# A change to a kernel

A Trainium2 kernel in raw Bass. Each change is traced through the code before it is run; then its result is given, and at the end why.

## The inputs

From the reference program:

~~~python
D_MODEL = 1024
BATCH = 1
SEQ = 256
DEPTH = 2
ATT_HEADS = 8
ATT_QK_DIM = 64
ATT_V_DIM = 2 * ATT_QK_DIM
ATT_QK_WIDTH = ATT_HEADS * 2 * ATT_QK_DIM
ATT_WIDTH = ATT_HEADS * ATT_V_DIM
Q_BLOCK = 128
ROPE_THETA = 10000.0
LAMBDA_STD = 0.1
CONV_WIDTH = D_MODEL
CONV_TAPS = 31
CONV_LN_EPS = 1e-5
RWKV_WIDTH = D_MODEL
RWKV_HEAD_DIM = 64
RWKV_HEADS = RWKV_WIDTH // RWKV_HEAD_DIM
DECAY_LORA = 64
AAA_LORA = 64
GATE_LORA = 128
RWKV_GN_EPS = 64e-5
ATT_IN = 2 * ATT_QK_WIDTH + ATT_WIDTH
CONV_IN = 2 * CONV_WIDTH
RWKV_IN = 3 * RWKV_WIDTH + DECAY_LORA + AAA_LORA + GATE_LORA
N_BRANCH = 3
GATE_IN = N_BRANCH * D_MODEL
C_IN = ATT_IN + CONV_IN + RWKV_IN + GATE_IN
PEER_HEADS = 8
PEER_TOPK = 16
N_KEYS = 128
N_EXPERTS = N_KEYS * N_KEYS
PEER_QUERY_DIM = 256
PEER_HALF = PEER_QUERY_DIM // 2
PEER_CHUNK = 128
NORM_EPS = 1e-6
MAX_POS_OFFSET = 4096
kernel_name = "hybrid_gated_diffattn_conformer_rwkv7_peer"
~~~

The reference program's inputs, by name, type and shape:

~~~text
x: float32 [1, 256, 1024]
c: float32 [1, 1024]
positions: int32 [1, 256]
w_ada: float32 [2, 1024, 6144]
b_ada: float32 [2, 6144]
norm1_g: float32 [2, 1024]
w_in: float32 [2, 1024, 11520]
lam_q1: float32 [2, 64]
lam_k1: float32 [2, 64]
lam_q2: float32 [2, 64]
lam_k2: float32 [2, 64]
att_head_g: float32 [2, 8, 128]
w_att_o: float32 [2, 1024, 1024]
conv_w: float32 [2, 31, 1024]
conv_b: float32 [2, 1024]
conv_ln_g: float32 [2, 1024]
conv_ln_b: float32 [2, 1024]
w_conv_o: float32 [2, 1024, 1024]
rwkv_mu: float32 [2, 3328]
rwkv_w0: float32 [2, 1024]
rwkv_w2: float32 [2, 64, 1024]
rwkv_a0: float32 [2, 1024]
rwkv_a2: float32 [2, 64, 1024]
rwkv_g2: float32 [2, 128, 1024]
rwkv_k_k: float32 [2, 1024]
rwkv_k_a: float32 [2, 1024]
rwkv_r_k: float32 [2, 16, 64]
rwkv_gn_g: float32 [2, 1024]
rwkv_gn_b: float32 [2, 1024]
w_rwkv_o: float32 [2, 1024, 1024]
w_out: float32 [2, 1024, 1024]
norm2_g: float32 [2, 1024]
peer_w_q: float32 [2, 1024, 2048]
peer_key1: float32 [2, 128, 128]
peer_key2: float32 [2, 128, 128]
peer_u: float32 [2, 16384, 1024]
peer_v: float32 [2, 16384, 1024]
final_g: float32 [1024]
~~~

## The kernel

This version passes the check below. Parts that the changes do not touch are left out, as marked.

~~~python
from contextlib import ExitStack
import concourse.bass as bass
from concourse import mybir
import numpy as np
P = 128
T = 256
D = 1024
KD = D // P
TT = T // P
DEPTH = 2
H = 8
RH = 16
HN = 64
TAPS = 31
KEYS = 128
EPS = 1e-6
LN_EPS = 1e-5
GN_EPS = 64e-5
DECAY = float(np.exp(-0.5))
N_ADA, N_Z, N_O = 6 * D // T, 45, 4
ADA = 0
Z = ADA + N_ADA
Z_CONV, Z_RWKV, Z_QK, Z_V, Z_GATE = Z, Z + 8, Z + 21, Z + 29, Z + 33
ATT_O = Z + N_Z
CONV_O = ATT_O + N_O
LORA = CONV_O + N_O
RWKV_O = LORA + 1
W_OUT = RWKV_O + N_O
W_Q = W_OUT + N_O
PEER = W_Q + H * 2 * P // T
CHUNKS = KEYS
BLOCKS = PEER + CHUNKS
SLOTS = 4
BLK = KD * T
PRM = {}
# ... lines 36 to 39 left out
    PRM[_name] = (_n, _n + _w)
    _n += _w
N_PRM = _n
CST = {}
# ... lines 44 to 48 left out
N_CST = _n
LEVELS = 7
GRP = 8
def constants():
    c = np.zeros((P, N_CST), np.float32)
    def put(name, a):
        c[:, CST[name][0]:CST[name][1]] = a
    i, j = np.arange(P)[:, None], np.arange(P)[None, :]
    put("ident", i == j)
    put("ones", 1.0)
    put("head_ones", i // HN == j // HN)
    strict, incl = (i < j), (i <= j)
    put("pair_mask", np.concatenate([strict, incl, strict, incl], 1))
    levels = [((i // (2 * b) == j // (2 * b)) & (i // b % 2 == 0) & (j // b % 2 == 1)) for b in (1, 2, 4, 8, 16, 32, 64)]
    put("merge_mask", np.concatenate(levels, 1))
    put("causal", np.concatenate([np.zeros((P, P)), np.where(j <= i, 0.0, -3.0e38)], 1))
    put("iota", j + 0 * i)
    put("scan_keep", (np.arange(T)[None, :] % P != 0) + 0 * i)
    put("inv_freq", (np.float32(10000.0) ** (-(np.arange(32, dtype=np.float32)) / 32))[np.arange(P) % 32][:, None])
    put("eps", np.array([[EPS, LN_EPS, GN_EPS]]) + 0 * i)
    return c
def two_pi_parts():
    parts, rest = [], 2.0 * np.pi
    for bits in (7, 11, 30):
        e = 2.0 ** (np.floor(np.log2(rest)) - bits)
        p = np.floor(rest / e) * e
        parts.append(float(p))
        rest -= p
    return parts
class Chain:
    def __init__(self, eng, sem):
        self.eng, self.sem, self.n = eng, sem, 0
    def join(self, ins):
        self.n += 1
        ins.then_inc(self.sem, 1)
        self.eng.wait_ge(self.sem, self.n)
def build(nc, stream, prm_dram, cst_dram, pos_dram, c_dram, fg_dram, x_dram, out_dram, dbg=None):
    F32, F32R, I32, U32 = mybir.dt.float32, mybir.dt.float32r, mybir.dt.int32, mybir.dt.uint32
    ACT, ALU = mybir.ActivationFunctionType, mybir.AluOpType
    X = mybir.AxisListType.X
    with ExitStack() as ctx:
        def sb(name, shape, dt=F32):
            return ctx.enter_context(nc.sbuf_tensor(name, shape, dt))
        def sem(name):
            return ctx.enter_context(nc.semaphore(name))
        region_at = -(-nc.sbuf_base // 32) * 32
        R = sb("region", [P, 32768])
        ring = sb("ring", [P, SLOTS, BLK])
        xT = sb("xT", [P, KD, T])
        hT = sb("hT", [P, KD, T])
        cst = sb("cst", [P, N_CST])
        prm = sb("prm", [P, N_PRM])
# ... lines 101 to 107 left out
        small = sb("small", [P, 256])
        route = sb("route", [P, 3, T])
        ps = ctx.enter_context(nc.psum_tensor("ps", [P, 8, 512], F32))
        def K(name):
            return cst[:, CST[name][0]:CST[name][1]]
        def V(name, i=None):
            a, b = PRM[name]
            return prm[:, a:b] if i is None else prm[:, a + i:a + i + 1]
        def view(off, *shape):
            n = int(np.prod(shape))
            ap = R[:, off:off + n]
            if len(shape) == 1:
                return ap
            names = "abcd"[:len(shape)]
            return ap.rearrange(f"p ({' '.join(names)}) -> p {' '.join(names)}", **{k: s for k, s in zip(names, shape)})
        ident, ones, head_ones = K("ident"), K("ones"), K("head_ones")
# ... lines 124 to 143 left out
        AR = view(23040, KD, TT, 2, P)
# ... lines 145 to 152 left out
        XY = view(18944, GRP, 2, P)
# ... lines 154 to 157 left out
        smid = view(32256, 4, HN)
        sqx = view(0, KD, T)
        q2 = view(0, 16, T)
        scs = view(4096, 16, KEYS)
        wk = view(6144, 16, KEYS)
        cand = view(8192, H, 16, 16)
        cwk = view(10240, H, 16, 16)
        eq = view(12288, P, 16)
        tv = view(14336, 16, 16)
        ti = view(14592, 16, 16)
        tif = view(14848, 16, 16)
        top = view(15104, H, 16)
        seli = view(15232, H, 16)
        ab = view(15360, 2, P)
        abf = view(15616, 2, P)
        i12 = view(15872, 3, P)
        C = [view(16384 * tt, KEYS, P) for tt in range(TT)]
        hot = sb("hot", [P, 2, 8, P])
        act_s = hot[:, 0, :, :].rearrange("p a c -> p (a c)").rearrange("p (n t) -> p n t", n=4)
        act_w = hot[:, 1, :, :].rearrange("p a c -> p (a c)").rearrange("p (n t) -> p n t", n=4)
        def peer(name, off, *shape, dt=F32R):
            return nc.alloc_sbuf_tensor_at(name, [P, *shape], dt, offset=region_at + 4 * off)
        h_hi, h_lo = peer("h_hi", 0, KD, T), peer("h_lo", 2048, KD, T)
        u_hi, u_lo = peer("u_hi", 4096, 2, D), peer("u_lo", 6144, 2, D)
        v_hi, v_lo = peer("v_hi", 8192, 4, D), peer("v_lo", 12288, 4, D)
        w_hi, w_lo = peer("w_hi", 16384, 2, T), peer("w_lo", 16896, 2, T)
        c_row = peer("c_row", 17408, 4, T, dt=F32)
        gates_dram = nc.dram_tensor("gate_rows", (KEYS, P, T), F32, kind="Internal").ap()
# ... lines 186 to 188 left out
        stag = sb("stag", [P, 3, 16])
        zero = sb("zero", [P, P])
        landed = [sem(f"block_landed{s}") for s in range(SLOTS)]
        used = sem("block_used")
        bank_read = [sem(f"bank_read{b}") for b in range(4)]
# ... lines 194 to 196 left out
        names = ("squares", "sumsq", "root", "h_ready", "ada_sum", "zraw_read", "glu_ready", "rope_added",
# ... lines 198 to 202 left out
                 "red_mm", "kk_root", "zeroed", "lam_sum", "lam_exp",
                 "att_squares", "conv_act", "lora_act", "gn_squares", "ln_squares", "bonus_prod", "rwkv_out", "merged_ready", "normed",
                 "ln_affine", "decay_sums", "decays", "centred", "top_shifted", "top_exp", "route_ready", "staged",
                 "c_silu", "row_hot", "pool_steps", "gates_stored", "u_hi", "u_lo", "v_hi", "w_raw", "w_hi", "w_split", "mixed", "h_split")
        S = {n: sem(n) for n in names}
        layer_done, layer_go, seen = sem("layer_done"), sem("layer_go"), sem("layer_seen")
        cst_in, first, stored, dbg_s = sem("cst_landed"), sem("first_steps"), sem("stored"), sem("dbg_s")
# ... lines 210 to 213 left out
        def gi(n):
            return n - Z if n < LORA else n - Z - 1
        def bank(n):
            return gi(n) % 4
        def bank_wait(eng, n):
            if gi(n) // 4:
                eng.wait_ge(bank_read[bank(n)], gi(n) // 4)
        def was_read(eng, n):
            eng.wait_ge(bank_read[bank(n)], gi(n) // 4 + 1)
        def pair(n):
            return ps[:, bank(n), :].rearrange("p (a t) -> p a t", a=2)
        def gate_blocks(u, place):
            if place == 0:
                return [Z_GATE + (u if u < 4 else 4 + 2 * (u - 4))]
            return [Z_GATE + 5 + 2 * (u - 4)] if u >= 4 else []
        class Stages:
            def __init__(self, eng):
                self.eng, self.k = eng, 0
            def meet(self):
                self.k += 1
                self.eng.drain().then_inc(stage, 1)
                self.eng.wait_ge(stage, 4 * self.k)
        def layer_end(eng, l, clears=False):
            if not clears:
                eng.drain().then_inc(layer_done, 1)
                eng.wait_ge(layer_go, l + 1)
                eng.sem_inc(seen, 1)
            else:
                eng.drain()
                eng.wait_ge(layer_done, l * 4 + 4)
                eng.sem_inc(seen, 1)
                for s in cleared:
                    eng.sem_clear(s)
                eng.sem_inc(layer_go, 1)
# ... lines 248 to 270 left out
        def _(pe):
            mm = nc.tensor.matmul
            def arrived(n):
                pe.wait_ge(landed[n % SLOTS], 16 * (n // SLOTS + 1))
            def project(n, src, token_major=False):
                arrived(n)
                bank_wait(pe, n)
                w, o = blk[n % SLOTS], pair(n)
                for a in range(2):
                    for k in range(KD):
                        if token_major:
                            ins = mm(o[:, a, :], src[:, k, a * P:(a + 1) * P], w[:, k, :], start=k == 0, stop=k == KD - 1)
                        else:
                            ins = mm(o[:, a, :], w[:, k, a * P:(a + 1) * P], src[:, k, :], start=k == 0, stop=k == KD - 1)
                ins.then_inc(used, 1)
            def norm_sum(count):
                pe.wait_ge(S["squares"], count)
                for k in range(KD):
                    ins = mm(ps[:, 4, 0:T], ones, sqx[:, k, :], start=k == 0, stop=k == KD - 1)
                ins.then_inc(S["sumsq"], 1)
            def head_sums(src, w):
                for k in range(KD):
                    ins = mm(ps[:, 4 + k // 2, (k % 2) * T:(k % 2 + 1) * T], w, src[:, k, :], start=True, stop=True)
                ins.then_inc(S["red_mm"], 1)
            def total_sum(src):
                for k in range(KD):
                    ins = mm(ps[:, 4, 0:T], ones, src[:, k, :], start=k == 0, stop=k == KD - 1)
                ins.then_inc(S["red_mm"], 1)
            pe.wait_ge(cst_in, 64)
            with pe.Fori(0, DEPTH) as l:
# ... lines 301 to 454 left out
                st.meet()
                norm_sum(2)
                pe.wait_ge(S["h_ready"], 2)
                for n in range(W_Q, PEER):
                    project(n, hT)
                st.meet()
                for tt in range(TT):
                    if tt:
                        pe.wait_ge(S["key_read"], 1)
                    for i in range(16):
                        kT = prm[:, PRM["keys"][0] + (i % 2) * KEYS:PRM["keys"][0] + (i % 2 + 1) * KEYS]
                        ins = mm(ps[:, 4 + i // 4, (i % 4) * P:(i % 4 + 1) * P], q2[:, i, tt * P:(tt + 1) * P], kT, start=True, stop=True)
                    ins.then_inc(S["key_mm"], 1)
                for tt in range(TT):
                    pe.wait_ge(S["route_ready"], tt + 1)
                    if tt:
                        pe.wait_ge(S["route_copied"], 1)
                    for i in range(3):
                        ins = nc.tensor.transpose(ps[:, 0, i * P:(i + 1) * P], i12[:, i, :], ident)
                    ins.then_inc(S["route_T"], 1)
                st.meet()
                with pe.Fori(0, T // 16) as g:
                    for q in range(4):
                        pe.wait_ge(S["hot_ready"], g * 4 + (q + 1))
                        pe.wait_ge(S["row_hot"], g * 4 + (q + 2))
                        pe.wait_ge(S["gates_copied"], g * 4 + (q + 1))
                        for t in range(4):
# ... lines 482 to 485 left out
                for b in range(4):
                    mm(ps[:, 4 + b, :], zero[:, :], K("pair_mask"), start=True, stop=False, skip_group_check=True)
                pe.wait_ge(S["h_split"], 1)
                def scores(c, g=0):
                    pe.wait_ge(S["u_lo"], 4 * g + (c + 1))
                    if c >= 4:
                        pe.wait_ge(S["s_gelu"], 4 * g + (c - 3))
                    for k in range(KD):
                        uh, ul = (u[:, c % 2, k * P:(k + 1) * P] for u in (u_hi, u_lo))
                        for i, (x, y) in enumerate(((uh, h_hi), (uh, h_lo), (ul, h_hi))):
                            ins = mm(ps[:, c % 4, 0:T], x, y[:, k, :], start=k == 0 and i == 0, stop=k == KD - 1 and i == 2)
                    ins.then_inc(S["s_ready"], 1)
                def mix(c, g=0):
                    pe.wait_ge(used, 4 * g + (PEER + c + 1))
                    pe.wait_ge(S["w_split"], 4 * g + (c + 1))
                    for k in range(KD):
                        vh, vl = (v[:, c % 4, k * P:(k + 1) * P] for v in (v_hi, v_lo))
                        for x, y in ((vh, w_hi), (vh, w_lo), (vl, w_hi)):
                            ins = mm(ps[:, 4 + k // 2, (k % 2) * T:(k % 2 + 1) * T], x, y[:, c % 2, :],
                                     start=False, stop=False, skip_group_check=True)
                    ins.then_inc(S["mixed"], 1)
# ... lines 507 to 524 left out
        def _(act):
            A = nc.scalar.activation
            def norm_root(count):
                A(sqx, xT[:, :, :], ACT.Square).then_inc(S["squares"], 1)
                act.wait_ge(S["sumsq"], count)
                A(rstd[:, :], ps[:, 4, 0:T], ACT.Sqrt, bias=eps[0], scale=1.0 / D).then_inc(S["root"], 1)
# ... lines 531 to 534 left out
            with act.Fori(0, DEPTH) as l:
# ... lines 536 to 560 left out
                def gate(n):
                    i = n - Z_GATE
                    act.wait_ge(used, n + 1)
                    A(gates[:, 2 * i:2 * i + 2, :], pair(n), ACT.Sigmoid).then_inc(bank_read[bank(n)], 1)
# ... lines 565 to 625 left out
                for g in range(4):
# ... lines 627 to 631 left out
                    for tt in range(TT):
                        e = g * TT + tt
                        act.wait_ge(S["rhs_mm"], e + 1)
                        A(rhs_u[:, 0:4, :], ps[:, 6, 0:T].rearrange("p (s i) -> p s i", s=4), ACT.Copy).then_inc(S["rhs_copied"], 1)
                        act.wait_ge(S["u_mm"], e + 1)
                        A(uu[:, 0:4, :], ps[:, 7, 0:T].rearrange("p (s i) -> p s i", s=4), ACT.Copy).then_inc(S["u_copied"], 1)
                        act.wait_ge(S["y_mm"], e + 1)
                        A(yT[:, 2 * g:2 * g + 2, tt * P:(tt + 1) * P], ps[:, 6, 0:T].rearrange("p (s q) -> p s q", s=2),
                          ACT.Copy).then_inc(S["y_copied"], 1)
                st.meet()
                act.wait_ge(S["centred"], 1)
# ... lines 643 to 645 left out
                    .then_inc(S["root"], 1)
                st.meet()
                norm_root(2)
                for i in range(8):
                    n = W_Q + i
                    act.wait_ge(used, n + 1)
                    A(q2[:, 2 * i:2 * i + 2, :], pair(n), ACT.Copy).then_inc(bank_read[bank(n)], 1)
                st.meet()
                for tt in range(TT):
                    act.wait_ge(S["key_mm"], tt + 1)
                    if tt:
                        act.wait_ge(S["route_ready"], 1)
                    A(scs, ps[:, 4:8, :].rearrange("p b (a t) -> p (b a) t", a=4), ACT.Copy).then_inc(S["key_read"], 1)
                    act.wait_ge(S["top_shifted"], tt + 1)
                    A(top, top, ACT.Exp).then_inc(S["top_exp"], 1)
                    act.wait_ge(S["route_T"], tt + 1)
                    A(route[:, :, tt * P:(tt + 1) * P], ps[:, 0, 0:3 * P].rearrange("p (i t) -> p i t", i=3), ACT.Copy)\
                        .then_inc(S["route_copied"], 1)
                st.meet()
                act.sem_inc(S["gates_copied"], 4)
                for tt in range(TT):
# ... lines 667 to 669 left out
                            A(C[tt][:, :, bass.ds(g * 16 + 4 * q, 4)], ps[:, q, :].rearrange("p (t i) -> p i t", t=4), ACT.Copy)\
                                .then_inc(S["gates_copied"], 1)
                    act.wait_ge(S["gates_copied"], 4 + P // 4 * (tt + 1))
                    act.dma_start(gates_dram[:, :, tt * P:(tt + 1) * P].rearrange("i p t -> p i t"), C[tt]).then_inc(S["gates_stored"], 16)
                act.wait_ge(S["gates_stored"], 32)
                st.meet()
                for c in range(2):
                    act.dma_start(c_row[:, c, :], gates_dram[c]).then_inc(row_in[c], 16)
                def split_hi(c, which, g=0):
                    slot = (PEER + c) % SLOTS
                    if which == "u":
                        act.wait_ge(landed[slot], 16 * g + 16 * ((PEER + c) // SLOTS + 1))
                        if c >= 2:
                            act.wait_ge(S["s_ready"], 4 * g + (c - 1))
                        A(u_hi[:, c % 2, :], ring[:, slot, 0:D], ACT.Copy).then_inc(S["u_hi"], 1)
                    else:
                        if c >= 4:
                            act.wait_ge(S["mixed"], 4 * g + (c - 3))
                        A(v_hi[:, c % 4, :], ring[:, slot, D:], ACT.Copy).then_inc(S["v_hi"], 1)
                def gelu(c, g=0, more=True):
                    if c >= 2:
                        act.wait_ge(S["w_split"], 4 * g + (c - 1))
                    if more:
                        i = (c + 2) % 4
                        act.dma_start(c_row[:, i, :], gates_dram[4 * g + (c + 2)]).then_inc(row_in[i], 16)
                    act.wait_ge(S["s_ready"], 4 * g + (c + 1))
                    A(act_s[:, c % 4, :], ps[:, c % 4, 0:T], ACT.Gelu).then_inc(S["s_gelu"], 1)
                def act_step(i, g=0):
                    if i + 1 >= 0:
                        gelu(i + 1, g, more=i + 3 < CHUNKS)
                    if i + 3 < CHUNKS:
                        split_hi(i + 3, "u", g)
                    if 0 <= i + 2 < CHUNKS:
                        split_hi(i + 2, "v", g)
                for i in range(-3, 2):
                    act_step(i)
                with act.Fori(0, CHUNKS // 4 - 2) as g:
                    for i in range(2, 6):
                        act_step(i, g)
                for i in range(CHUNKS - 6, CHUNKS - 1):
# ... lines 710 to 714 left out
        def _(dve):
            vec = nc.vector
            def modulate(which, shift, count, gains=None):
                dve.wait_ge(S["root"], count)
                ch.join(vec.reciprocal(rstd[:, :], rstd[:, :]))
                for k in range(KD):
                    g1 = gs[:, which, k:k + 1] if gains is None else gains[:, k:k + 1]
                    ins = vec.scalar_tensor_tensor(hT[:, k, :], xT[:, k, :], g1, rstd[:, :], ALU.mult, ALU.mult)
                if shift is None:
                    ins.then_inc(S["normed"], 1)
                    return
                ch.join(ins)
                for k in range(KD):
                    ins = vec.tensor_scalar(hT[:, k, :], hT[:, k, :], ada[:, shift + k:shift + k + 1], None, ALU.add)
                ins.then_inc(S["h_ready"], 1)
# ... lines 730 to 750 left out
            with dve.Fori(0, DEPTH) as l:
# ... lines 752 to 782 left out
                def taps(a, b):
                    for tap in range(a, b):
                        for k in range(KD):
                            if tap == 0:
                                ins = vec.tensor_scalar(cy[:, k, :], upad[:, k, 0:T], V("conv_w", k), V("conv_b", k), ALU.mult, ALU.add)
                            else:
                                ins = vec.scalar_tensor_tensor(cy[:, k, :], upad[:, k, tap:tap + T], V("conv_w", tap * KD + k),
                                                               cy[:, k, :], ALU.mult, ALU.add)
                        ch.join(ins)
# ... lines 792 to 966 left out
                for i in range(4):
                    n = RWKV_O + i
                    t = sg[:, 2 * i:2 * i + 2, :]
                    dve.wait_ge(used, n + 1)
                    vec.tensor_tensor(t, pair(n), gates[:, 16 + 2 * i:18 + 2 * i, :], ALU.mult).then_inc(bank_read[bank(n)], 1)
                    was_read(dve, n)
                    ins = vec.tensor_tensor(merged[:, 2 * i:2 * i + 2, :], merged[:, 2 * i:2 * i + 2, :], t, ALU.add)
                ins.then_inc(S["merged_ready"], 1)
                for i in range(4):
                    n = W_OUT + i
                    dve.wait_ge(used, n + 1)
                    for a in range(2):
                        k = 2 * i + a
                        ins = vec.scalar_tensor_tensor(xT[:, k, :], pair(n)[:, a, :], gate1[:, 0, k:k + 1], xT[:, k, :], ALU.mult, ALU.add)
                    ins.then_inc(bank_read[bank(n)], 1)
                st.meet()
                modulate(1, 24, 4)
                st.meet()
                for tt in range(TT):
                    dve.wait_ge(S["key_read"], tt + 1)
                    for i in range(16):
                        ins = vec.max(tv[:, i, 0:8], scs[:, i, :])
                    ch.join(ins)
                    tiu = ti.bitcast(U32)
                    for i in range(16):
                        vec.max_index(tiu[:, i, 0:8], tv[:, i, 0:8], scs[:, i, :])
                        ins = vec.match_replace(wk[:, i, :], tv[:, i, 0:8], scs[:, i, :], -3.0e38)
                    ch.join(ins)
                    for i in range(16):
                        ins = vec.max(tv[:, i, 8:16], wk[:, i, :])
                    ch.join(ins)
                    for i in range(16):
                        ins = vec.max_index(tiu[:, i, 8:16], tv[:, i, 8:16], wk[:, i, :])
                    ch.join(ins)
                    tvh = tv.rearrange("p (h c) k -> p h c k", c=2)
                    ch.join(vec.tensor_copy(tif, tiu))
                    for h in range(H):
                        ins = vec.tensor_tensor(cand[:, h, :, :], tvh[:, h, 0, :].rearrange("p (a o) -> p a o", o=1).broadcast_to([P, 16, 16]),
                                                tvh[:, h, 1, :].rearrange("p (o a) -> p o a", o=1).broadcast_to([P, 16, 16]), ALU.add)
                    ch.join(ins)
                    cf = cand.rearrange("p h a b -> p h (a b)")
                    wf = cwk.rearrange("p h a b -> p h (a b)")
                    selu = seli.bitcast(U32)
                    for h in range(H):
                        ins = vec.max(top[:, h, 0:8], cf[:, h, :])
                    ch.join(ins)
                    for h in range(H):
                        vec.max_index(selu[:, h, 0:8], top[:, h, 0:8], cf[:, h, :])
                        ins = vec.match_replace(wf[:, h, :], top[:, h, 0:8], cf[:, h, :], -3.0e38)
                    ch.join(ins)
                    for h in range(H):
                        ins = vec.max(top[:, h, 8:16], wf[:, h, :])
                    ch.join(ins)
                    for h in range(H):
                        ins = vec.max_index(selu[:, h, 8:16], top[:, h, 8:16], wf[:, h, :])
                    ch.join(ins)
                    ch.join(vec.tensor_copy(small[:, 40:48], top[:, :, 0]))
                    vec.tensor_tensor(top, top, small[:, 40:48].rearrange("p (h o) -> p h o", o=1).broadcast_to([P, H, 16]), ALU.subtract)\
                        .then_inc(S["top_shifted"], 1)
                    abu, sf = ab.bitcast(U32), selu.rearrange("p h k -> p (h k)")
                    vec.tensor_scalar(abu[:, 0, :], sf, 4, None, ALU.logical_shift_right)
                    ch.join(vec.tensor_scalar(abu[:, 1, :], sf, 15, None, ALU.bitwise_and))
                    ch.join(vec.tensor_copy(abf, abu))
                    if tt:
                        dve.wait_ge(S["route_T"], 1)
                    tih = tif.rearrange("p (h c) k -> p h c k", c=2)
                    for c in range(2):
                        io = K("iota")[:, 0:16].rearrange("p (o k) -> p o k", o=1).broadcast_to([P, P, 16])
                        ch.join(vec.tensor_tensor(eq, io, abf[:, c, :].rearrange("p (k o) -> p k o", o=1).broadcast_to([P, P, 16]), ALU.is_equal))
                        for h in range(H):
                            e8 = eq[:, 16 * h:16 * h + 16, :]
                            ins = vec.tensor_tensor(e8, e8, tih[:, h, c, :].rearrange("p (o k) -> p o k", o=1).broadcast_to([P, 16, 16]), ALU.mult)
                        ch.join(ins)
                        ch.join(vec.tensor_reduce(i12[:, c, :], eq, X, ALU.add))
                    dve.wait_ge(S["top_exp"], tt + 1)
                    ch.join(vec.tensor_reduce(small[:, 48:56], top, X, ALU.add))
                    ch.join(vec.reciprocal(small[:, 48:56], small[:, 48:56]))
                    vec.tensor_tensor(i12[:, 2, :].rearrange("p (h k) -> p h k", h=H), top,
                                      small[:, 48:56].rearrange("p (h o) -> p h o", o=1).broadcast_to([P, H, 16]), ALU.mult)\
                        .then_inc(S["route_ready"], 1)
                    dve.wait_ge(S["route_ready"], tt + 1)
                st.meet()
                with dve.Fori(0, T // 16) as g:
                    dve.wait_ge(S["row_hot"], g * 4 + 1)
                    vec.tensor_copy(stag[:, :, :], route[:, :, bass.ds(g * 16, 16)]).then_inc(S["staged"], 1)
                    dve.wait_ge(S["staged"], g + 1)
                    for q in range(4):
                        dve.wait_ge(S["gates_copied"], g * 4 + (q + 3))
                        for t in range(4):
                            u = 4 * q + t
                            s = u % 8
                            ins = vec.tensor_scalar(hot[:, 0, s, :], K("iota"), stag[:, 0, u:u + 1], stag[:, 2, u:u + 1],
                                                    ALU.is_equal, ALU.mult)
                        ins.then_inc(S["hot_ready"], 1)
                    dve.wait_ge(S["hot_ready"], g * 4 + 4)
                st.meet()
                ch.join(vec.tensor_copy(h_hi[:, :, :], hT[:, :, :]))
                vec.tensor_tensor(h_lo[:, :, :], hT[:, :, :], h_hi[:, :, :].bitcast(F32), ALU.subtract).then_inc(S["h_split"], 1)
                def split_lo(c, which, g=0):
                    slot = (PEER + c) % SLOTS
                    if which == "u":
                        dve.wait_ge(S["u_hi"], 4 * g + (c + 1))
                        vec.tensor_tensor(u_lo[:, c % 2, :], ring[:, slot, 0:D], u_hi[:, c % 2, :].bitcast(F32), ALU.subtract)\
                            .then_inc(S["u_lo"], 1)
                    else:
                        dve.wait_ge(S["v_hi"], 4 * g + (c + 1))
                        vec.tensor_tensor(v_lo[:, c % 4, :], ring[:, slot, D:], v_hi[:, c % 4, :].bitcast(F32), ALU.subtract)\
                            .then_inc(used, 1)
                def weigh(c, g=0):
                    dve.wait_ge(row_in[c % 4], 16 * g + 16 * (c // 4 + 1))
                    dve.wait_ge(S["s_gelu"], 4 * g + (c + 1))
                    w = act_w[:, c % 2, :]
                    vec.tensor_tensor(w, act_s[:, c % 4, :], c_row[:, c % 4, :], ALU.mult).then_inc(S["w_raw"], 1)
                    if c >= 2:
                        dve.wait_ge(S["mixed"], 4 * g + (c - 1))
                    dve.wait_ge(S["w_raw"], 4 * g + (c + 1))
                    vec.tensor_copy(w_hi[:, c % 2, :], w).then_inc(S["w_hi"], 1)
                    dve.wait_ge(S["w_hi"], 4 * g + (c + 1))
                    vec.tensor_tensor(w_lo[:, c % 2, :], w, w_hi[:, c % 2, :].bitcast(F32), ALU.subtract).then_inc(S["w_split"], 1)
                def dve_step(i, g=0):
                    if i + 1 >= 0:
                        weigh(i + 1, g)
                    if i + 3 < CHUNKS:
                        split_lo(i + 3, "u", g)
                    if 0 <= i + 2 < CHUNKS:
                        split_lo(i + 2, "v", g)
# ... lines 1093 to 1109 left out
        def _(pool):
            gp = nc.gpsimd
            with pool.Fori(0, DEPTH) as l:
# ... lines 1113 to 1123 left out
                for g in range(4):
                    pool.wait_ge(S["pairs_masked"], (g + 1) * GRP)
                    for lev in range(LEVELS):
                        lm = K("merge_mask")[:, lev * P:(lev + 1) * P].rearrange("p (o q) -> p o q", o=1).broadcast_to([P, 4, P])
                        for half in range(2):
# ... lines 1129 to 1132 left out
                                pool.wait_ge(S["dxy_added"], e - 1)
                            hs = slice(half * 4, half * 4 + 4)
                            gp.tensor_tensor(Ct[:, hs, :], Gm[:, hs, 0, :], lm, ALU.mult).then_inc(S["ct_ready"], 1)
                for _ in range(4):
                    st.meet()
                pool.sem_inc(S["row_hot"], 1)
                with pool.Fori(0, T // 16) as g:
                    for q in range(4):
# ... lines 1141 to 1143 left out
                        pool.sem_inc(S["pool_steps"], 1)
                        for t in range(4):
                            u = 4 * q + t
                            ins = gp.tensor_scalar(hot[:, 1, u % 8, :], K("iota"), stag[:, 1, u:u + 1], None, ALU.is_equal)
                        ins.then_inc(S["row_hot"], 1)
                for _ in range(2):
                    st.meet()
                layer_end(pool, l, clears=True)
def lay_out(inputs):
    f = lambda n: np.asarray(inputs[n])
    L = DEPTH
    stream = np.empty((L * BLOCKS, P, BLK), np.float32)
    def tiles(w):
        n = w.shape[1] // T
        return w.reshape(KD, P, n, T).transpose(2, 1, 0, 3).reshape(n, P, BLK)
# ... lines 1159 to 1170 left out
    prm = np.zeros((L, P, N_PRM), np.float32)
# ... lines 1172 to 1184 left out
        def put(name, a):
            prm[l, :, PRM[name][0]:PRM[name][1]] = a
# ... lines 1187 to 1206 left out
def kernel(**inputs):
    import concourse.bacc as _bacc
    from concourse.bass_utils import run_bass_kernel_spmd as _run
    nc = _bacc.Bacc("TRN2", target_bir_lowering=False, num_devices=1)
    arrays = lay_out(inputs)
    args = [nc.dram_tensor(f"in_{n}", a.shape, mybir.dt.from_np(a.dtype), kind="ExternalInput").ap() for n, a in arrays.items()]
    out = nc.dram_tensor("out", (P, KD, T), mybir.dt.float32, kind="ExternalOutput").ap()
    build(nc, *args, out)
    r = _run(nc, [{f"in_{n}": a for n, a in arrays.items()}], core_ids=[0])
    return np.ascontiguousarray(r.results[0]["out"].transpose(2, 1, 0).reshape(1, T, D))
~~~

## The check

Each version is built for the chip and then run in the instruction-level simulator with its race detector on. The run must end, and the outputs must be finite and agree with the reference within bounds. A version can fail by a data race, a semaphore race, a deadlock, NaN or inf, wrong values, a read of memory that it has not written, or a refusal by the build. The simulator fills memory that was never written with NaN and refuses most reads of bytes that still belong to an earlier tile. The race detector takes semaphore waits and drains, with what follows from them, as order. Queue order serves between TensorE's matmuls and transposes, except in the row-tile case below; on another engine it does not order a compute instruction's write after an earlier compute instruction's read, whatever the distance. It also counts as data races, when nothing orders them, two engines on one PSUM bank and 32-partition quadrant, reads included; two matmuls from different row tiles of one tiling mode into one bank and quadrant; and two Pool instructions in which different Q7 cores both read or both write the same 16 partitions, the cores being counted from each operand's start partition. A wait on an engine's compute instruction covers its earlier compute instructions. Most reads of SBUF or PSUM bytes last written under another tensor's name are refused, padding included.

## Change 1, to the kernel above

~~~diff
--- before.py
+++ after.py
@@ -49,6 +49,8 @@
 N_CST = _n
 LEVELS = 7
 GRP = 8
+EARLY = 16
+VEC_ROWS = ((0,), (0, 1))
 def constants():
     c = np.zeros((P, N_CST), np.float32)
     def put(name, a):
@@ -158,19 +160,19 @@
         smid = view(32256, 4, HN)
         sqx = view(0, KD, T)
         q2 = view(0, 16, T)
-        scs = view(4096, 16, KEYS)
-        wk = view(6144, 16, KEYS)
-        cand = view(8192, H, 16, 16)
-        cwk = view(10240, H, 16, 16)
-        eq = view(12288, P, 16)
-        tv = view(14336, 16, 16)
-        ti = view(14592, 16, 16)
-        tif = view(14848, 16, 16)
-        top = view(15104, H, 16)
-        seli = view(15232, H, 16)
-        ab = view(15360, 2, P)
-        abf = view(15616, 2, P)
-        i12 = view(15872, 3, P)
+        scs = view(4096, H, 4, KEYS)
+        wk = view(8192, 4, KEYS)
+        cand = view(8704, TT, 16, 16)
+        cwk = view(9216, TT, 16, 16)
+        tv = view(9728, 2 * TT * H, 16)
+        ti = view(10240, 2 * TT * H, 16)
+        tif = view(10752, 2 * TT * H, 16)
+        top = view(11264, TT * H, 16)
+        seli = view(11520, TT * H, 16)
+        ab = view(11776, 2, T)
+        abf = view(12288, 2, T)
+        i12 = view(12800, TT, 3, P)
+        eq = view(16384, 2, T, 16)
         C = [view(16384 * tt, KEYS, P) for tt in range(TT)]
         hot = sb("hot", [P, 2, 8, P])
         act_s = hot[:, 0, :, :].rearrange("p a c -> p (a c)").rearrange("p (n t) -> p n t", n=4)
@@ -203,7 +205,7 @@
                  "red_mm", "kk_root", "zeroed", "lam_sum", "lam_exp",
                  "att_squares", "conv_act", "lora_act", "gn_squares", "ln_squares", "bonus_prod", "rwkv_out", "merged_ready", "normed",
                  "ln_affine", "decay_sums", "decays", "centred", "top_shifted", "top_exp", "route_ready", "staged",
-                 "c_silu", "row_hot", "pool_steps", "gates_stored", "u_hi", "u_lo", "v_hi", "w_raw", "w_hi", "w_split", "mixed", "h_split")
+                 "c_silu", "row_hot", "pool_steps", "gates_stored", "first_stored", "u_hi", "u_lo", "v_hi", "w_raw", "w_hi", "w_split", "mixed", "h_split")
         S = {n: sem(n) for n in names}
         layer_done, layer_go, seen = sem("layer_done"), sem("layer_go"), sem("layer_seen")
         cst_in, first, stored, dbg_s = sem("cst_landed"), sem("first_steps"), sem("stored"), sem("dbg_s")
@@ -455,23 +457,26 @@
                 st.meet()
                 norm_sum(2)
                 pe.wait_ge(S["h_ready"], 2)
-                for n in range(W_Q, PEER):
-                    project(n, hT)
-                st.meet()
+                def key_scores(h):
+                    was_read(pe, W_Q + h)
+                    if h >= 4:
+                        pe.wait_ge(S["key_read"], h - 3)
+                    for tt in range(TT):
+                        for c in range(2):
+                            kT = prm[:, PRM["keys"][0] + c * KEYS:PRM["keys"][0] + (c + 1) * KEYS]
+                            ins = mm(ps[:, 4 + h % 4, (2 * tt + c) * P:(2 * tt + c + 1) * P], q2[:, 2 * h + c, tt * P:(tt + 1) * P], kT,
+                                     start=True, stop=True)
+                    ins.then_inc(S["key_mm"], 1)
+                for h in range(H):
+                    project(W_Q + h, hT)
+                    if h:
+                        key_scores(h - 1)
+                key_scores(H - 1)
+                pe.wait_ge(S["route_ready"], 1)
                 for tt in range(TT):
-                    if tt:
-                        pe.wait_ge(S["key_read"], 1)
-                    for i in range(16):
-                        kT = prm[:, PRM["keys"][0] + (i % 2) * KEYS:PRM["keys"][0] + (i % 2 + 1) * KEYS]
-                        ins = mm(ps[:, 4 + i // 4, (i % 4) * P:(i % 4 + 1) * P], q2[:, i, tt * P:(tt + 1) * P], kT, start=True, stop=True)
-                    ins.then_inc(S["key_mm"], 1)
-                for tt in range(TT):
-                    pe.wait_ge(S["route_ready"], tt + 1)
-                    if tt:
-                        pe.wait_ge(S["route_copied"], 1)
-                    for i in range(3):
-                        ins = nc.tensor.transpose(ps[:, 0, i * P:(i + 1) * P], i12[:, i, :], ident)
-                    ins.then_inc(S["route_T"], 1)
+                    for j in range(3):
+                        ins = nc.tensor.transpose(ps[:, tt, j * P:(j + 1) * P], i12[:, tt, j, :], ident)
+                ins.then_inc(S["route_T"], 1)
                 st.meet()
                 with pe.Fori(0, T // 16) as g:
                     for q in range(4):
@@ -646,21 +651,19 @@
                     .then_inc(S["root"], 1)
                 st.meet()
                 norm_root(2)
-                for i in range(8):
-                    n = W_Q + i
-                    act.wait_ge(used, n + 1)
-                    A(q2[:, 2 * i:2 * i + 2, :], pair(n), ACT.Copy).then_inc(bank_read[bank(n)], 1)
-                st.meet()
-                for tt in range(TT):
-                    act.wait_ge(S["key_mm"], tt + 1)
-                    if tt:
-                        act.wait_ge(S["route_ready"], 1)
-                    A(scs, ps[:, 4:8, :].rearrange("p b (a t) -> p (b a) t", a=4), ACT.Copy).then_inc(S["key_read"], 1)
-                    act.wait_ge(S["top_shifted"], tt + 1)
-                    A(top, top, ACT.Exp).then_inc(S["top_exp"], 1)
-                    act.wait_ge(S["route_T"], tt + 1)
-                    A(route[:, :, tt * P:(tt + 1) * P], ps[:, 0, 0:3 * P].rearrange("p (i t) -> p i t", i=3), ACT.Copy)\
-                        .then_inc(S["route_copied"], 1)
+                for h in range(H + 1):
+                    if h < H:
+                        n = W_Q + h
+                        act.wait_ge(used, n + 1)
+                        A(q2[:, 2 * h:2 * h + 2, :], pair(n), ACT.Copy).then_inc(bank_read[bank(n)], 1)
+                    if h:
+                        act.wait_ge(S["key_mm"], h)
+                        A(scs[:, h - 1, :, :], ps[:, 4 + (h - 1) % 4, :].rearrange("p (a t) -> p a t", a=4), ACT.Copy).then_inc(S["key_read"], 1)
+                act.wait_ge(S["top_shifted"], 1)
+                A(top, top, ACT.Exp).then_inc(S["top_exp"], 1)
+                act.wait_ge(S["route_T"], 1)
+                A(route.rearrange("p i (a t) -> p a i t", a=2), ps[:, 0:2, 0:3 * P].rearrange("p a (i t) -> p a i t", i=3), ACT.Copy)\
+                    .then_inc(S["route_copied"], 1)
                 st.meet()
                 act.sem_inc(S["gates_copied"], 4)
                 for tt in range(TT):
@@ -670,8 +673,14 @@
                             A(C[tt][:, :, bass.ds(g * 16 + 4 * q, 4)], ps[:, q, :].rearrange("p (t i) -> p i t", t=4), ACT.Copy)\
                                 .then_inc(S["gates_copied"], 1)
                     act.wait_ge(S["gates_copied"], 4 + P // 4 * (tt + 1))
-                    act.dma_start(gates_dram[:, :, tt * P:(tt + 1) * P].rearrange("i p t -> p i t"), C[tt]).then_inc(S["gates_stored"], 16)
-                act.wait_ge(S["gates_stored"], 32)
+                    to = gates_dram[:, :, tt * P:(tt + 1) * P].rearrange("i p t -> p i t")
+                    if tt == 0:
+                        act.dma_start(to, C[0]).then_inc(S["gates_stored"], 16)
+                    else:
+                        act.dma_start(to[:, :EARLY], C[1][:, :EARLY]).then_inc(S["first_stored"], 16)
+                        act.dma_start(to[:, EARLY:], C[1][:, EARLY:]).then_inc(S["gates_stored"], 16)
+                act.wait_ge(S["gates_stored"], 16)
+                act.wait_ge(S["first_stored"], 16)
                 st.meet()
                 for c in range(2):
                     act.dma_start(c_row[:, c, :], gates_dram[c]).then_inc(row_in[c], 16)
@@ -703,6 +712,7 @@
                         split_hi(i + 2, "v", g)
                 for i in range(-3, 2):
                     act_step(i)
+                act.wait_ge(S["gates_stored"], 32)
                 with act.Fori(0, CHUNKS // 4 - 2) as g:
                     for i in range(2, 6):
                         act_step(i, g)
@@ -981,70 +991,70 @@
                     ins.then_inc(bank_read[bank(n)], 1)
                 st.meet()
                 modulate(1, 24, 4)
-                st.meet()
-                for tt in range(TT):
-                    dve.wait_ge(S["key_read"], tt + 1)
-                    for i in range(16):
-                        ins = vec.max(tv[:, i, 0:8], scs[:, i, :])
+                tiu, selu = ti.bitcast(U32), seli.bitcast(U32)
+                for h in range(H):
+                    dve.wait_ge(S["key_read"], h + 1)
+                    four = [(tt, c, tt * 16 + 2 * h + c, scs[:, h, 2 * tt + c, :]) for tt in range(TT) for c in range(2)]
+                    for tt, c, i, x in four:
+                        ins = vec.max(tv[:, i, 0:8], x)
                     ch.join(ins)
-                    tiu = ti.bitcast(U32)
-                    for i in range(16):
-                        vec.max_index(tiu[:, i, 0:8], tv[:, i, 0:8], scs[:, i, :])
-                        ins = vec.match_replace(wk[:, i, :], tv[:, i, 0:8], scs[:, i, :], -3.0e38)
+                    for tt, c, i, x in four:
+                        vec.max_index(tiu[:, i, 0:8], tv[:, i, 0:8], x)
+                        ins = vec.match_replace(wk[:, 2 * tt + c, :], tv[:, i, 0:8], x, -3.0e38)
                     ch.join(ins)
-                    for i in range(16):
-                        ins = vec.max(tv[:, i, 8:16], wk[:, i, :])
+                    for tt, c, i, x in four:
+                        ins = vec.max(tv[:, i, 8:16], wk[:, 2 * tt + c, :])
                     ch.join(ins)
-                    for i in range(16):
-                        ins = vec.max_index(tiu[:, i, 8:16], tv[:, i, 8:16], wk[:, i, :])
+                    for tt, c, i, x in four:
+                        vec.max_index(tiu[:, i, 8:16], tv[:, i, 8:16], wk[:, 2 * tt + c, :])
+                    for tt in range(TT):
+                        i = tt * 16 + 2 * h
+                        ins = vec.tensor_tensor(cand[:, tt, :, :], tv[:, i, :].rearrange("p (a o) -> p a o", o=1).broadcast_to([P, 16, 16]),
+                                                tv[:, i + 1, :].rearrange("p (o a) -> p o a", o=1).broadcast_to([P, 16, 16]), ALU.add)
                     ch.join(ins)
-                    tvh = tv.rearrange("p (h c) k -> p h c k", c=2)
-                    ch.join(vec.tensor_copy(tif, tiu))
-                    for h in range(H):
-                        ins = vec.tensor_tensor(cand[:, h, :, :], tvh[:, h, 0, :].rearrange("p (a o) -> p a o", o=1).broadcast_to([P, 16, 16]),
-                                                tvh[:, h, 1, :].rearrange("p (o a) -> p o a", o=1).broadcast_to([P, 16, 16]), ALU.add)
+                    cf, wf = (a.rearrange("p t a b -> p t (a b)") for a in (cand, cwk))
+                    for tt in range(TT):
+                        ins = vec.max(top[:, tt * H + h, 0:8], cf[:, tt, :])
                     ch.join(ins)
-                    cf = cand.rearrange("p h a b -> p h (a b)")
-                    wf = cwk.rearrange("p h a b -> p h (a b)")
-                    selu = seli.bitcast(U32)
-                    for h in range(H):
-                        ins = vec.max(top[:, h, 0:8], cf[:, h, :])
+                    for tt in range(TT):
+                        m = tt * H + h
+                        vec.max_index(selu[:, m, 0:8], top[:, m, 0:8], cf[:, tt, :])
+                        ins = vec.match_replace(wf[:, tt, :], top[:, m, 0:8], cf[:, tt, :], -3.0e38)
                     ch.join(ins)
-                    for h in range(H):
-                        vec.max_index(selu[:, h, 0:8], top[:, h, 0:8], cf[:, h, :])
-                        ins = vec.match_replace(wf[:, h, :], top[:, h, 0:8], cf[:, h, :], -3.0e38)
+                    for tt in range(TT):
+                        ins = vec.max(top[:, tt * H + h, 8:16], wf[:, tt, :])
                     ch.join(ins)
-                    for h in range(H):
-                        ins = vec.max(top[:, h, 8:16], wf[:, h, :])
+                    for tt in range(TT):
+                        m = tt * H + h
+                        ins = vec.max_index(selu[:, m, 8:16], top[:, m, 8:16], wf[:, tt, :])
                     ch.join(ins)
-                    for h in range(H):
-                        ins = vec.max_index(selu[:, h, 8:16], top[:, h, 8:16], wf[:, h, :])
-                    ch.join(ins)
-                    ch.join(vec.tensor_copy(small[:, 40:48], top[:, :, 0]))
-                    vec.tensor_tensor(top, top, small[:, 40:48].rearrange("p (h o) -> p h o", o=1).broadcast_to([P, H, 16]), ALU.subtract)\
-                        .then_inc(S["top_shifted"], 1)
-                    abu, sf = ab.bitcast(U32), selu.rearrange("p h k -> p (h k)")
-                    vec.tensor_scalar(abu[:, 0, :], sf, 4, None, ALU.logical_shift_right)
-                    ch.join(vec.tensor_scalar(abu[:, 1, :], sf, 15, None, ALU.bitwise_and))
-                    ch.join(vec.tensor_copy(abf, abu))
-                    if tt:
-                        dve.wait_ge(S["route_T"], 1)
-                    tih = tif.rearrange("p (h c) k -> p h c k", c=2)
-                    for c in range(2):
-                        io = K("iota")[:, 0:16].rearrange("p (o k) -> p o k", o=1).broadcast_to([P, P, 16])
-                        ch.join(vec.tensor_tensor(eq, io, abf[:, c, :].rearrange("p (k o) -> p k o", o=1).broadcast_to([P, P, 16]), ALU.is_equal))
-                        for h in range(H):
-                            e8 = eq[:, 16 * h:16 * h + 16, :]
-                            ins = vec.tensor_tensor(e8, e8, tih[:, h, c, :].rearrange("p (o k) -> p o k", o=1).broadcast_to([P, 16, 16]), ALU.mult)
-                        ch.join(ins)
-                        ch.join(vec.tensor_reduce(i12[:, c, :], eq, X, ALU.add))
-                    dve.wait_ge(S["top_exp"], tt + 1)
-                    ch.join(vec.tensor_reduce(small[:, 48:56], top, X, ALU.add))
-                    ch.join(vec.reciprocal(small[:, 48:56], small[:, 48:56]))
-                    vec.tensor_tensor(i12[:, 2, :].rearrange("p (h k) -> p h k", h=H), top,
-                                      small[:, 48:56].rearrange("p (h o) -> p h o", o=1).broadcast_to([P, H, 16]), ALU.mult)\
-                        .then_inc(S["route_ready"], 1)
-                    dve.wait_ge(S["route_ready"], tt + 1)
+                def by_group(a):
+                    return a.rearrange("p (m o) -> p m o", o=1).broadcast_to([P, TT * H, 16])
+                ch.join(vec.tensor_copy(small[:, 40:56], top[:, :, 0]))
+                vec.tensor_tensor(top, top, by_group(small[:, 40:56]), ALU.subtract).then_inc(S["top_shifted"], 1)
+                abu, sf = ab.bitcast(U32), selu.rearrange("p m k -> p (m k)")
+                vec.tensor_copy(tif, tiu)
+                vec.tensor_scalar(abu[:, 0, :], sf, 4, None, ALU.logical_shift_right)
+                ch.join(vec.tensor_scalar(abu[:, 1, :], sf, 15, None, ALU.bitwise_and))
+                ch.join(vec.tensor_copy(abf, abu))
+                tih = tif.rearrange("p (m c) k -> p m c k", c=2)
+                io = K("iota")[:, 0:16].rearrange("p (o k) -> p o k", o=1).broadcast_to([P, T, 16])
+                for c in range(2):
+                    ins = vec.tensor_tensor(eq[:, c], io, abf[:, c, :].rearrange("p (k o) -> p k o", o=1).broadcast_to([P, T, 16]), ALU.is_equal)
+                ch.join(ins)
+                for c in range(2):
+                    e4 = eq[:, c].rearrange("p (m k) j -> p m k j", k=16)
+                    key = tih[:, :, c, :].rearrange("p m (o k) -> p m o k", o=1).broadcast_to([P, TT * H, 16, 16])
+                    ins = vec.tensor_tensor(e4, e4, key, ALU.mult)
+                ch.join(ins)
+                for c in range(2):
+                    for tt in range(TT):
+                        ins = vec.tensor_reduce(i12[:, tt, c, :], eq[:, c, tt * P:(tt + 1) * P, :], X, ALU.add)
+                dve.wait_ge(S["top_exp"], 1)
+                ch.join(vec.tensor_reduce(small[:, 56:72], top, X, ALU.add))
+                ch.join(vec.reciprocal(small[:, 56:72], small[:, 56:72]))
+                vec.tensor_tensor(i12[:, :, 2, :].rearrange("p t (h k) -> p t h k", h=H), top.rearrange("p (t h) k -> p t h k", t=TT),
+                                  by_group(small[:, 56:72]).rearrange("p (t h) k -> p t h k", t=TT), ALU.mult).then_inc(S["route_ready"], 1)
                 st.meet()
                 with dve.Fori(0, T // 16) as g:
                     dve.wait_ge(S["row_hot"], g * 4 + 1)
@@ -1054,14 +1064,16 @@
                         dve.wait_ge(S["gates_copied"], g * 4 + (q + 3))
                         for t in range(4):
                             u = 4 * q + t
-                            s = u % 8
-                            ins = vec.tensor_scalar(hot[:, 0, s, :], K("iota"), stag[:, 0, u:u + 1], stag[:, 2, u:u + 1],
+                            if t in VEC_ROWS[q % 2]:
+                                vec.tensor_scalar(hot[:, 1, u % 8, :], K("iota"), stag[:, 1, u:u + 1], None, ALU.is_equal)
+                            ins = vec.tensor_scalar(hot[:, 0, u % 8, :], K("iota"), stag[:, 0, u:u + 1], stag[:, 2, u:u + 1],
                                                     ALU.is_equal, ALU.mult)
                         ins.then_inc(S["hot_ready"], 1)
                     dve.wait_ge(S["hot_ready"], g * 4 + 4)
-                st.meet()
+                dve.wait_ge(S["gates_stored"], 16)
                 ch.join(vec.tensor_copy(h_hi[:, :, :], hT[:, :, :]))
                 vec.tensor_tensor(h_lo[:, :, :], hT[:, :, :], h_hi[:, :, :].bitcast(F32), ALU.subtract).then_inc(S["h_split"], 1)
+                st.meet()
                 def split_lo(c, which, g=0):
                     slot = (PEER + c) % SLOTS
                     if which == "u":
@@ -1144,7 +1156,8 @@
                         pool.sem_inc(S["pool_steps"], 1)
                         for t in range(4):
                             u = 4 * q + t
-                            ins = gp.tensor_scalar(hot[:, 1, u % 8, :], K("iota"), stag[:, 1, u:u + 1], None, ALU.is_equal)
+                            if t not in VEC_ROWS[q % 2]:
+                                ins = gp.tensor_scalar(hot[:, 1, u % 8, :], K("iota"), stag[:, 1, u:u + 1], None, ALU.is_equal)
                         ins.then_inc(S["row_hot"], 1)
                 for _ in range(2):
                     st.meet()
~~~

### Trace

1. The diff in order:
- Constants: `EARLY = 16` and `VEC_ROWS` are added.
- Region views are repacked: `scs`, `wk`, `cand`, `cwk`, `tv` to `i12`. `eq` goes to 16384.
- Semaphore `first_stored` is added to `names`.
- PE: `key_scores(h)` is interleaved with the W_Q projections. The `st.meet()` after the projections goes. Both transposes use banks 0 and 1 with one `route_T`.
- ACT: `q2` and `scs` copies are interleaved per head. Its `st.meet()` goes. There is one Exp and one `route` copy.
- ACT: the second gate store is split over `first_stored` and `gates_stored`. The waits become 16 and 16, and 32 moves later.
- DVE: routing is done per head. The `st.meet()` after `modulate(1, 24, 4)` goes. Some row one-hots move here. The `h_hi`/`h_lo` split moves ahead of the next meet.
- Pool: the one-hots are filtered by `VEC_ROWS`. Its meets stay as they were.

2. Views, added up in floats: `scs` 4096 to 8192, `wk` to 8704, `cand` to 9216, `cwk` to 9728, `tv` to 10240, `ti` to 10752, `tif` to 11264, `top` to 11520, `seli` to 11776, `ab` to 12288, `abf` to 12800, `i12` (2·3·128 = 768) to 13568. `eq` takes 2·256·16 = 8192, from 16384 to 24576, inside 32768. `q2` holds 0 to 4096. None of these overlap. `sqx` shares 0 to 2048 with `q2`, but ACT's first `q2` copy waits on `used`, which PE raises after the `norm_sum(2)` matmuls. That ordering holds.

3. Is the key-score traffic ordered without the removed meet? For h=0, `was_read(pe, W_Q)` waits until ACT's `q2` copy has incremented that bank's `bank_read`. For h=4, bank 4 is reused after `key_read >= 1`, which is the copy of h=0. For h=7, bank 7 needs `key_read >= 4`, the copy of h=3. Bank 4 also held the norm sum. ACT's Sqrt read it and incremented `root`, DVE waited on that, and `h_ready` released PE. ACT's pass h copies `q2` for h and then `scs` for h-1, while PE does project(h) and then scores(h-1). There is no cycle: project(h+1) does not need `scs` h-1, and scores h-1 needs only the earlier `q2` copy and, from head 4 on, the `scs` copy of four heads before. This hunk closes.

4. DVE routing: each head waits `key_read >= h+1`. The rank lists are joined before they are read. In `for tt, c, i, x in four: vec.max_index(...)` the results go to `tiu` and are read by `vec.tensor_copy(tif, tiu)` many joins later. The join after the `cand` adds comes on a later compute instruction of the same engine, and a wait on a compute instruction covers the engine's earlier compute instructions. `tif` is written before the join on the second `tensor_scalar`. The `i12` reductions for c=0,1 precede the join on `small[:, 56:72]`, and PE waits for `route_ready`, which comes from a later instruction. `top` is read by the maximum copy, joined, shifted and handed over with `top_shifted`. The later sum waits for `top_exp`. `small[:, 40:72]` fits in 256. No fault here.

5. Transposes: PE waits for `route_ready >= 1`, then writes banks 0 and 1. Those banks last held W_Q data, and `was_read` covered the copies. ACT reads both banks after `route_T`. This is sound.

6. Meets. `meet` does `self.eng.drain().then_inc(stage, 1)` and `self.eng.wait_ge(stage, 4 * self.k)`, so PE, ACT, DVE and Pool must all make the same number of calls per layer. The change per engine is:
- PE loses the call after the W_Q projections and gains none: -1.
- ACT loses the call after the `q2` copies and gains none: -1.
- DVE loses the call after `modulate` (-1). The call after the hot loop is removed and put back after `h_lo` (0). Net -1.
- Pool keeps `for _ in range(4): st.meet()` and later `for _ in range(2): st.meet()`: 0.

7. Could left-out lines restore the balance? They do not change. In the passing version, if each engine makes K calls per layer, the final target 4K is reached. Unequal counts there could not have reached it, since the engine with the most calls would wait for more increments than exist. After the change PE, ACT and DVE make K-1 calls and Pool K. At most 3(K-1)+K = 4K-3 increments occur, and Pool's last wait is 4K. This shortfall does not depend on where the hidden meets lie.

8. Where does it stop first? After the RWKV groups, the printed ACT calls before the gate stage were four: after the groups, after `root`, after `q2`, after routing. They matched Pool's four. Now there are three. Count `stage` from zero at that point. The three common meets give 12, and Pool's fourth drain makes 13. Pool waits for 16. Its `pool.sem_inc(S["row_hot"], 1)` follows that wait. DVE enters its hot loop and stops at `dve.wait_ge(S["row_hot"], g * 4 + 1)`, which is 1 at g=0. PE stops at `hot_ready >= 1`, which DVE has not raised. Neither can reach its next meet, so 16 never arrives. If hidden meets shifted Pool's place, step 7 still leaves its last meet unsatisfied.

9. Hot rows: for even q DVE builds t=0 and Pool t=1..3. For odd q DVE builds t=0,1 and Pool t=2,3. Every row is written, and Pool's `ins` is always bound since t=3 is Pool's. PE waits on both `hot_ready` and `row_hot`, and DVE's increment is on an instruction after its row writes. DVE's slot reuse waits on `gates_copied`, as its other half of `hot` does.

10. Gate stores: the early part covers 16·128 = 2048 floats, 16384 to 18432, which is exactly `w_hi`, `w_lo` and `c_row`. The first steps load rows 0 to 4, all below 16. However, DVE's `gates_stored >= 16` is meant for the C[0] store, while the C[1][EARLY:] store raises the same semaphore and is issued with no wait on the first. The Trainium skill's DMA page states that two DMAs in flight on one semaphore can satisfy a partial count together, and that completion is not FIFO per issuing engine. That is a possible semaphore race, with `h_hi` written over C[0] as its consequence. The C[1][EARLY:] store comes after the gate stage, which step 8 does not let finish.

11. Weighing: the unmatched Pool meet is certain on every schedule and, on the printed counts, stops the first layer at the entry to the gate stage. The shared `gates_stored` count is a second fault, met only later. The forecast is a hang, with Pool waiting on `stage`, DVE on `row_hot` and PE on `hot_ready`.

Verdict before the run: it deadlocks (chance of passing: 3 in 100).

### Result

The version deadlocked.

~~~text
DeadlockException: Deadlock detected!
simulate(): machine quiescent with 5 timeline(s) still parked — deadlock:
  Core 0: PE waits for DVE, DVE waits for PL, PL waits for ACT, ACT waits for PE.
  The program has branches, so an instruction said to be still to come may never run.
  Core 0: PE is stuck at I-2844 (RegisterAlu, just before kernel.py:488): hot_ready (Sem158) is 0 and must be >= 1. DVE I-5599 (TensorScalarPtr, kernel.py:1069) would add 1, but comes 8 instructions after I-6222, where DVE is stuck; 3 more instructions would add to it.
  Core 0: DVE is stuck at I-6222 (FusedRegOps, just before kernel.py:1061): row_hot (Sem188) is 0 and must be >= 1. PL I-6014 (EventSemaphore) would add 1, but PL is stuck at it; 4 more instructions would add to it.
  Core 0: PL is stuck at I-6014 (EventSemaphore): stage_done (Sem114) is 37 and must be >= 40. ACT I-3441 (Drain, just before kernel.py:575) adds 1 on each pass of its loop, and ACT is stuck in that loop at I-6203; 44 more instructions would add to it.
  Core 0: ACT is stuck at I-6203 (FusedRegOps, just before kernel.py:673): gates_mm (Sem159) is 0 and must be >= 1. PE I-2850 (Matmult, kernel.py:488) would add 1, but comes 5 instructions after I-2844, where PE is stuck; 3 more instructions would add to it.
  Core 0: SP is stuck at I-6196 (FusedRegOps, just before kernel.py:264): block_used (Sem104) is 94 and must be >= 95. PE I-211 (Matmult, kernel.py:286) adds 1 on each pass of its loop, and PE is stuck in that loop at I-2844; 85 more instructions would add to it.
~~~

## Trying a fix

Steps 6 to 8 found it: PL at 37 of 40 on stage_done is one drain beyond nine common meets, and its fourth printed meet has no partner. Pool must make three. Step 10's shared gates_stored count is also cured: the tail store shall follow the first store's completion.

~~~diff
--- before.py
+++ after.py
@@ -679,6 +679,6 @@
                     else:
                         act.dma_start(to[:, :EARLY], C[1][:, :EARLY]).then_inc(S["first_stored"], 16)
+                        act.wait_ge(S["gates_stored"], 16)
                         act.dma_start(to[:, EARLY:], C[1][:, EARLY:]).then_inc(S["gates_stored"], 16)
-                act.wait_ge(S["gates_stored"], 16)
                 act.wait_ge(S["first_stored"], 16)
                 st.meet()
@@ -1146,5 +1146,5 @@
                             hs = slice(half * 4, half * 4 + 4)
                             gp.tensor_tensor(Ct[:, hs, :], Gm[:, hs, 0, :], lm, ALU.mult).then_inc(S["ct_ready"], 1)
-                for _ in range(4):
+                for _ in range(3):
                     st.meet()
                 pool.sem_inc(S["row_hot"], 1)
~~~

All four engines now meet equally often, so row_hot, hot_ready and gates_mm can advance. The tail store's increments come after the 16 that DVE counts, so its wait names the C[0] store alone. The moved wait depends only on a store already issued, so it adds no cycle. The risk is what the hang hid: the split one-hots, the early h_hi write, and whether the left-out clearing list takes in first_stored, which is likely. A pass is more probable than not. Chance of passing: 82 in 100.

The patched version passed the check.

The pass confirms that three Pool meets restore the balance and that the patched version as a whole ends with right values; it was not run on a chip. The patch cures the hang. The store hunk is not proven. It gives up the overlap of the tail store with the `C[0]` store. Another place to mend is the semaphore: a separate one for the tail store, with its own wait before the loop.

## Why change 1 failed

`meet` waits for `4 * self.k`, so PE, ACT, DVE and Pool must call it equally often; the rule comes from the code. Before the change, Pool's fourth call was matched by one on each other engine. A chip would hang too: the code's own counts leave the wait unsatisfiable, and the Trainium skill's hang page lists unsatisfiable semaphore waits as a usual cause.

The trace in hindsight. The trace's forecast was right. Step 6 decided it by counting -1, -1, -1 and 0, and step 8 followed the stop as the message reports it. Its 13 against 16, counted from a later start, is the message's 37 against 40 less six earlier meets of four. The left-out meets were handled by step 7's argument rather than guessed.

Step 10's possible second fault, two stores in flight raising `gates_stored` before a wait for 16, was not run, since the simulator stopped earlier. The patched version does not have it: the tail store is issued only after the count has reached 16. Whether the detector would have reported it is therefore not shown.

To carry over. When a change adds or removes calls to a barrier that counts one arrival per engine, count the resulting calls on every participating engine, including one whose loop of meets the change leaves untouched.
